# A change to a kernel

A Trainium2 kernel in Tile. Each change is traced through the code before it is run; then its result is given, and at the end why.

## The inputs

From the reference program:

~~~python
D_MODEL = 1024
BATCH = 1
SEQ = 256
DEPTH = 1
EPS = 1e-6
CONV_WIDTH = D_MODEL
CONV_K = 3
GDN_HEADS = 8
GDN_DK = 128
GDN_DV = 128
GDN_CONV_K = 4
GDN_CHUNK = 64
GDN_QK = GDN_HEADS * GDN_DK
GDN_VW = GDN_HEADS * GDN_DV
D_FF = 256 * ((8 * D_MODEL // 3 + 255) // 256)
FFN_CONV_K = 3
IN_SPLITS = (CONV_WIDTH, CONV_WIDTH, CONV_WIDTH, GDN_QK, GDN_QK, GDN_VW, GDN_VW, GDN_HEADS, GDN_HEADS, D_MODEL, D_MODEL)
IN_WIDTH = sum(IN_SPLITS)
ATT_GROUPS = ((128, 1), (512, 4), (2048, 16))
ATT_HEADS_PER_GROUP = 4
ATT_HEADS = ATT_HEADS_PER_GROUP * len(ATT_GROUPS)
ATT_HEAD_DIM = 128
ATT_BLOCK = 128
ATT_W = ATT_HEADS * ATT_HEAD_DIM
ATT_OUT_W = ATT_HEADS_PER_GROUP * ATT_HEAD_DIM
RET_HEADS = 4
RET_QK_DIM = D_MODEL // RET_HEADS
RET_V_DIM = 2 * D_MODEL // RET_HEADS
RET_QK_W = RET_HEADS * RET_QK_DIM
RET_V_W = RET_HEADS * RET_V_DIM
RET_CHUNK = 128
D_FF_2 = 4 * D_MODEL
IN_W = sum(IN_SPLITS_2)
_drawn_inputs = setup_inputs
def setup_inputs(seed=0):
    out = dict(first_inputs(seed))
    for name, value in second_inputs(seed + 1).items():
        if name != "x":
            out[name + "_2"] = value
    return out
def setup_inputs(seed=0):
    import zlib
    import numpy as np
    out = dict(_drawn_inputs(seed))
    spreads = {}
    factors = {'gdn_norm_g': 7.382,
     'norm_ffn_g': 3.359,
     'norm1_g_2': 3.732,
     'q_norm_g_2': 8.0,
     'k_norm_g_2': 8.0,
     'ret_gn_g_2': 21.916,
     'ret_gn_b_2': 21.526,
     'norm2_g_2': 11.662}
    for name, (base, spread) in spreads.items():
        noise = np.random.default_rng([zlib.crc32(name.encode()), seed]).standard_normal(out[name].shape)
        drawn = base * np.exp(spread * noise) if base else spread * noise
        out[name] = jnp.asarray(drawn.astype(out[name].dtype))
    for name, factor in factors.items():
        out[name] = (out[name] * factor).astype(out[name].dtype)
    return out
~~~

## The kernel

This version passes the check below. Parts that the changes do not touch are left out, as marked.

~~~python
import numpy as np
import concourse.bass as bass
import concourse.tile as tile
from concourse import mybir
F32 = mybir.dt.float32
F32R = mybir.dt.float32r
I32 = mybir.dt.int32
AF = mybir.ActivationFunctionType
ALU = mybir.AluOpType
PSUM = bass.MemoryType.PSUM
MUL, ADD, SUB = ALU.mult, ALU.add, ALU.subtract
EPS = 1e-6
T = 256
D = 1024
RAW_BUFS = 3
N_BUCKETS = 14
HL_BUFS = 3
# ... lines 18 to 23 stand in the diff
        self.halves, self.cols, self.delay, self.start = halves, cols, delay, start
def constants():
    p = np.arange(128)
    ident = np.eye(128, dtype=np.float32)
# ... lines 28 to 33 left out
    cst = np.concatenate([ident, tri, neg] + lev + [np.ones((128, 128), np.float32)], axis=1)
# ... lines 35 to 55 left out
def build(tc, A):
    nc = tc.nc
    ACT, DVE, POOL, PE, SP = nc.scalar, nc.vector, nc.gpsimd, nc.tensor, nc.sync
# ... lines 59 to 61 left out
        raw_p = ctx.enter_context(tc.tile_pool(name="raw", bufs=RAW_BUFS))
        hl_p = ctx.enter_context(tc.tile_pool(name="hl", bufs=HL_BUFS))
        c_p = ctx.enter_context(tc.tile_pool(name="cst", bufs=1))
        b_p = ctx.enter_context(tc.tile_pool(name="buck", bufs=1))
        t_p = ctx.enter_context(tc.tile_pool(name="tmp", bufs=2))
# ... lines 67 to 69 left out
        x_p = ctx.enter_context(tc.tile_pool(name="psx", bufs=4, space=PSUM))
        ctx.enter_context(tc.manual_schedule())
        _build(tc, nc, A, ACT, DVE, POOL, PE, SP, raw_p, hl_p, c_p, b_p, t_p, m_p, s_p, d_p, x_p)
def _build(tc, nc, A, ACT, DVE, POOL, PE, SP, raw_p, hl_p, c_p, b_p, t_p, m_p, s_p, d_p, x_p):
# ... lines 74 to 79 left out
    def alloc(shape, dt=F32, what="bk"):
        if not free_tags:
            raise RuntimeError(f"no bucket for {what} at {cur}: {[v[1].name for v in tag_of.values()]}")
        tag = free_tags.pop()
        t = b_p.tile([128] + list(shape), dt, tag=tag, name=nm(what))
        tag_of[id(t)] = (tag, t)
        return t
    def free(*ts):
        for t in ts:
            free_tags.insert(0, tag_of.pop(id(t))[0])
    def tmp(tag, shape=(2, 256), dt=F32, bufs=None):
        return t_p.tile([128] + list(shape), dt, tag=tag, name=nm(tag), **({"bufs": bufs} if bufs else {}))
    def cst(name, shape, dt=F32):
        return c_p.tile(list(shape), dt, tag=name, name=name)
    def psx(shape=(512,)):
        t = x_p.tile([128, 512], F32, tag="x", name=nm("x"))
        return shaped(t, shape)
# ... lines 97 to 105 left out
    def act(out, in_, func, **kw):
        ACT.activation(out=out, in_=in_, func=func, **kw)
    def tt(eng, out, a, b, op):
        eng.tensor_tensor(out=out, in0=a, in1=b, op=op)
    def stt(out, in0, scalar, in1, op0, op1):
        DVE.scalar_tensor_tensor(out=out, in0=in0, scalar=scalar, in1=in1, op0=op0, op1=op1)
    def ts(out, in0, s1, op0, s2=None, op1=None):
        if s2 is None:
            DVE.tensor_scalar(out=out, in0=in0, scalar1=s1, scalar2=None, op0=op0)
        else:
            DVE.tensor_scalar(out=out, in0=in0, scalar1=s1, scalar2=s2, op0=op0, op1=op1)
    def f(ap):
        return ap.bitcast(F32)
    def split_act(hi, lo, src):
        act(hi, src, AF.Copy)
        tt(DVE, lo, src, f(hi), SUB)
    def pts(out, in0, s1, op0, s2=None, op1=None):
        if s2 is None:
# ... lines 124 to 142 stand in the diff
    def c_gdn(j, ft): return p_col(0, 8 + j * 24 + ft)
    def c_a(j, ft): return p_col(0, 104 + j * 8 + ft)
    def c_ffn(j, ft): return p_col(1, j * 44 + ft) if j < 2 else p_col(2, ft)
    def g_mix(ft): return p_col(0, ft)
    def g_ffn(ft): return p_col(1, 88 + ft)
    def g_fin(ft): return p_col(1, 96 + ft)
    def g_n1(ft): return p_col(1, 104 + ft)
# ... lines 150 to 160 left out
        (SP, ACT)[i].dma_start(out=x_tm[:, i, :], in_=xr_d[:, i, :])
    SP.dma_start(out=cm[:, 0, :], in_=A["c_mats"][:, 0:128])
    pr_rows = alloc([3, 128], what="prr")
    def rows(name, pat, t, r0, r1, s0=0):
        src = A[name]
        src = src.rearrange(pat, q=128)
        POOL.dma_start(out=pr_rows[r0:r1, t, :], in_=src[s0:s0 + r1 - r0, :])
# ... lines 168 to 177 left out
    POOL.dma_start(out=pr_rows[44:56, 2, :], in_=A["q_norm_g_2"].rearrange("o f q -> (o f) q"))
    POOL.dma_start(out=pr_rows[56:68, 2, :], in_=A["k_norm_g_2"].rearrange("o f q -> (o f) q"))
# ... lines 180 to 182 left out
    POOL.dma_start(out=adt[:, 0, :], in_=A["gdn_A_log"].rearrange("o h -> (o h)").partition_broadcast(128))
    POOL.dma_start(out=adt[:, 1, :], in_=A["gdn_dt_bias"].rearrange("o h -> (o h)").partition_broadcast(128))
    X = alloc([8, 256], what="X")
    Hh = alloc([8, 256], F32R, "Hh")
    Hl = alloc([8, 256], F32R, "Hl")
    S = {"x": (Hh, Hl)}
    def param_cols(t, n):
        ps = psd((128,))
        PE.transpose(ps[:, 0:n], pr_rows[0:n, t, :], ident[0:n, 0:n])
        act(prm[:, t, 0:n], ps[:, 0:n], AF.Copy)
    def startup():
# ... lines 194 to 200 left out
        DVE.reciprocal(out=r, in_=r)
# ... lines 202 to 211 left out
        for ft2 in range(4):
            ps = psx((2, 256))
            for j in range(2):
                ft = 2 * ft2 + j
                for i in range(2):
                    PE.transpose(ps[:, j, 128 * i:128 * i + 128], junk[:, i, 128 * ft:128 * ft + 128], ident)
            for j in range(2):
                ft = 2 * ft2 + j
                act(Hh[:, ft, :], ps[:, j, :], AF.Copy, scale=g_mix(ft))
# ... lines 221 to 232 stand in the diff
            for j in range(2):
                for i in range(2):
# ... lines 235 to 240 stand in the diff
    def w3(raw, kt, n):
        return raw[:, 0:kt * n].rearrange("p (k n) -> p k n", n=n)
    def load_w(name, k0, kt, c0, n):
        def go(raw):
            src = A[name][k0 * 128:(k0 + kt) * 128, c0:c0 + n] if len(A[name].shape) == 2 else A[name][0, k0 * 128:(k0 + kt) * 128, c0:c0 + n]
            SP.dma_start(out=w3(raw, kt, n), in_=src.rearrange("(k p) n -> p k n", p=128))
        return go
    def three(out, w, wl, xh, xl, first, last):
        PE.matmul(out, lhsT=w, rhs=xh, start=first, stop=False, skip_group_check=True)
        PE.matmul(out, lhsT=w, rhs=xl, start=False, stop=False, skip_group_check=True)
        PE.matmul(out, lhsT=wl, rhs=xh, start=False, stop=last, skip_group_check=True)
    def three_t(out, xh, xl, w, wl, first, last):
        PE.matmul(out, lhsT=xh, rhs=w, start=first, stop=False, skip_group_check=True)
        PE.matmul(out, lhsT=xh, rhs=wl, start=False, stop=False, skip_group_check=True)
        PE.matmul(out, lhsT=xl, rhs=w, start=False, stop=last, skip_group_check=True)
    def fm_job(name, c0, src, evac, k0=0, kt=8, n=256, ps_box=None, last=True, **kw):
        nf = n // 128
        box = ps_box if ps_box is not None else []
        kh = kt // 2
        def mm(H, L, half):
            fresh = not box
            if fresh:
                for _ in range(nf // 2):
                    box.append(psd((2, 256)))
            h3, l3 = w3(H, kh, n), w3(L, kh, n)
            drain(src)
            xh, xl = S[src]
            for k in range(kh):
                kk = half * kh + k
                for j in range(nf):
                    three(box[j // 2][:, j % 2, :], h3[:, k, 128 * j:128 * j + 128], l3[:, k, 128 * j:128 * j + 128],
                          xh[:, kk, :], xl[:, kk, :],
                          fresh and k == 0 and j % 2 == 0, last and kk == kt - 1 and j % 2 == 1)
        jobs.append(Job(load_w(name, k0, kt, c0, n), mm, (lambda: evac(box)) if evac else None, **kw))
    def tm_jobs(name, c0, src, evac, start=(), delay=0):
        box = []
        for half in range(2):
            def mm(H, L, part, half=half):
                if half == 0 and part == 0:
                    box.append(psd())
                    box.append(psd())
                h3, l3 = w3(H, 2, 512), w3(L, 2, 512)
                xh, xl = S[src]
                for k in range(2):
                    for i in range(2):
                        kk = 4 * half + 2 * part + k
                        three_t(box[i], xh[:, kk, 128 * i:128 * i + 128], xl[:, kk, 128 * i:128 * i + 128],
                                h3[:, k, :], l3[:, k, :], kk == 0, kk == 7)
            jobs.append(Job(load_w(name, 4 * half, 4, c0, 512), mm, (lambda: evac(box)) if half else None,
                            delay=delay if half else 0, start=start if half else ()))
# ... lines 291 to 294 left out
    KQ = [alloc([2, 8, 128], what="KQ") for _ in range(2)]
    V = alloc([8, 256], what="V")
    K, Q = ([t[:, w] for t in KQ] for w in range(2))
    def qkv_evac(dst, base, p):
        def go(box):
            ps = box[0]
            w = lambda t, j: c_gdn(t, base + 2 * p + j)
            acc, a2 = tmp("w", bufs=W_BUFS), tmp("w", bufs=W_BUFS)
            for j in range(2):
                act(acc[:, j, :], ps[:, j, :], AF.Copy, scale=w(3, j))
            for j in range(2):
                act(a2[:, j, :], ps[:, j, :], AF.Copy, scale=w(2, j))
            yield
            conv_taps(acc, ps, w, ((1, 2), (0, 3)))
# ... lines 309 to 314 stand in the diff
                    cs = slice(128 * c, 128 * c + 128)
                    tt(POOL, dst[c][:, 2 * p:2 * p + 2, :], acc[:, :, cs], a2[:, :, cs], MUL)
            else:
                tt(POOL, dst[:, 2 * p:2 * p + 2, :], acc, a2, MUL)
        return go
    gd = {}
    def ab_mm(H, L, half):
        ps = psd((256,))
# ... lines 323 to 327 left out
    def ab_evac():
# ... lines 329 to 332 left out
    def gates():
        ps = psx((2, 16))
# ... lines 335 to 338 left out
        bet, xx, na, u, m, s, s2, p, g = (sm(n) for n in ("bet", "sx", "sna", "su", "smx", "ss_", "ss2", "spp", "gg"))
# ... lines 340 to 349 left out
        DVE.reciprocal(out=s, in_=s)
# ... lines 351 to 355 left out
        for k in range(6, -1, -1):
            tt(POOL, fl(p), fl(p), fl(s2), MUL)
            pts(fl(p), fl(p), 1.0 / (2 * k + 1), ADD)
        pts(fl(s), fl(s), -2.0, MUL)
        tt(POOL, fl(p), fl(p), fl(s), MUL)
        tt(POOL, fl(p), fl(p), fl(m), SUB)
# ... lines 362 to 368 stand in the diff
        ps = psx((2, 8))
        for c in range(2):
            PE.matmul(ps[:, c, :], lhsT=tri, rhs=g[:, c, :], start=c == 0, stop=c == 1, skip_group_check=True)
        yield
        ng = cst("ng", [128, 16])
# ... lines 374 to 377 left out
        gam = alloc([16, 128], what="gam")
        for q in range(4):
# ... lines 380 to 385 left out
            for i in range(4):
                u = 4 * q + i
                stt(gam[:, u, :], ps[:, i, :], ng[:, u:u + 1], negm, ADD, ADD)
            if q > 0:
                act(gam[:, 4 * q - 4:4 * q, :], gam[:, 4 * q - 4:4 * q, :], AF.Exp)
        yield
        act(gam[:, 12:16, :], gam[:, 12:16, :], AF.Exp)
# ... lines 393 to 400 stand in the diff
        ks = alloc([2, 8, 128], what="ks")
        gd["ks"] = ks
        gd["sums"] = cst("gsum", [128, 2, 2, 8])
        for c in range(2):
            for half in range(2):
# ... lines 406 to 409 left out
                for i in range(4):
                    h = 4 * half + i
                    jk = tmp("jk", (128,))
                    act(jk, ps[:, i, :], AF.Square, accum_out=gd["sums"][:, 0, c, h:h + 1])
                if c == 0:
                    DVE.tensor_copy(out=ks[:, 0, 4 * half:4 * half + 4, :], in_=ps)
                yield
# ... lines 417 to 466 stand in the diff
            (POOL, ACT)[b % 2].dma_start(out=d1[b].rearrange("u r c -> r u c"), in_=U[bs, :, bs])
        ebd = alloc([2, 32, 32], what="ebd")
        blk, eb = ebd[0:64, 0], ebd[0:64, 1]
        POOL.dma_start(out=blk, in_=d1.rearrange("b u r c -> (b u) r c"))
        def subst():
            ef = eb.rearrange("p r c -> p (r c)")
            POOL.memset(ef, 0.0)
# ... lines 474 to 492 stand in the diff
            for _ in range(3):
                yield
            for dd, dst in ((d3, gd["Dm"]), (d2, gd["Em"])):
                for b in range(4):
                    bs = slice(32 * b, 32 * b + 32)
                    (POOL, ACT)[b % 2].dma_start(out=dst[bs, :, bs], in_=dd[b].rearrange("u r c -> r u c"))
            free(ebd)
            for _ in range(2):
# ... lines 501 to 522 stand in the diff
            hops += [[(1, q)] for q in range(4)] if lv < 1 else [[(1, 0), (1, 1)], [(1, 2), (1, 3)]]
            for hop in hops:
                got = []
                for st, q in hop:
                    sl = slice(4 * q, 4 * q + 4)
# ... lines 528 to 541 left out
                for st, sl, ps, pd in got:
                    if st == 0:
                        tt(DVE, P[:, sl, :], ps, lev_m[lv].unsqueeze(1).to_broadcast([128, 4, 128]), MUL)
                    else:
# ... lines 546 to 552 stand in the diff
        neg_e = cst("neg_e", [128, 8])
        POOL.tensor_scalar(out=neg_e, in0=gd["eg"][:, 1, :], scalar1=-1.0, scalar2=None, op0=MUL)
        for c in range(2):
            if c == 1:
                qs = alloc([8, 128], what="qs")
# ... lines 558 to 580 left out
            for half in range(2):
# ... lines 582 to 592 left out
                if c == 0:
                    DVE.tensor_copy(out=St[:, 4 * half:4 * half + 4, :], in_=pS)
                    act(dst, po, AF.Copy)
                else:
                    tt(DVE, dst, po, qs[:, 4 * half:4 * half + 4, :], ADD)
                for i in range(4):
                    h = 4 * half + i
# ... lines 600 to 607 stand in the diff
        POOL.tensor_scalar(out=sof, in0=sof, scalar1=1.0 / 128, scalar2=EPS, op0=MUL, op1=ADD)
        yield
        rsqrt(fo, sof, 16)
        tt(POOL, fo, fo, rqs, MUL)
# ... lines 612 to 621 left out
        for h2 in range(4):
# ... lines 623 to 627 left out
            t = tmp("w", bufs=W_BUFS)
            sl = slice(2 * h2, 2 * h2 + 2)
            stt(t, ps, g_gdn, zs[:, sl, :], MUL, MUL)
            split_act(Oh[:, sl, :], Ol[:, sl, :], t)
        free(o, zs)
# ... lines 633 to 640 stand in the diff
            bc["cg"] = tmp("keep")
            act(bc["cg"], box[0], AF.Copy)
            yield
        return go
    def xv_evac(p):
        def go(box):
            u = tmp("w", bufs=W_BUFS)
            tt(DVE, u, box[0], bc["cg"], MUL)
            acc = tmp("keep")
# ... lines 650 to 655 left out
    def bg_evac(p):
        def go(box):
# ... lines 658 to 662 left out
            sl = slice(2 * p, 2 * p + 2)
            split_act(S["ya"][0][:, sl, :], S["ya"][1][:, sl, :], u)
        return go
    def conv_jobs(p):
# ... lines 667 to 678 stand in the diff
                S["Y"] = alloc([8, 256], what="Y")
            act(S["Y"][:, 2 * p:2 * p + 2, :], box[0], AF.Copy)
            if p == 3:
                free(*S["ya"])
# ... lines 683 to 720 left out
    def yb_evac(p):
        def go(box):
            if p == 0:
                S["mix"] = (alloc([8, 256], F32R, "mxh"), alloc([8, 256], F32R, "mxl"))
            sl = slice(2 * p, 2 * p + 2)
            u = tmp("w", bufs=W_BUFS)
            tt(DVE, u, box[0], S["gb"][:, sl, :], MUL)
# ... lines 728 to 754 stand in the diff
                S[out_key] = (alloc([8, 256], F32R, "nh"), alloc([8, 256], F32R, "nl"))
                nrm["acc"] = cst("nacc", [128, 2, 256])
            oh, ol = S[out_key]
            sl = slice(2 * p, 2 * p + 2)
            x = S["X"]
            if p < 3:
                tt(DVE, x[:, sl, :], x[:, sl, :], box[0], ADD)
            for j in range(2):
                ft = 2 * p + j
# ... lines 764 to 768 left out
            for j in range(2):
                ft = 2 * p + j
                stt(ol[:, ft, :], x[:, ft, :], gcol(ft), f(oh[:, ft, :]), MUL, SUB)
            if p == 0:
                act(nrm["acc"], x[:, sl, :], AF.Square)
# ... lines 774 to 797 stand in the diff
    def up_evac(m, gate):
        def go(box):
            base = 2 * m + (0 if gate else 22)
            u = tmp("w", bufs=W_BUFS)
            tt(DVE, u, box[0], S["rb"].to_broadcast([128, 2, 256]), MUL)
            acc = tmp("w", bufs=W_BUFS)
            for j in range(2):
# ... lines 805 to 812 stand in the diff
                ff["gs", m] = gs
                tt(POOL, gs, acc, sg, MUL)
            else:
                while ("gs", m) not in ff:
                    yield
# ... lines 818 to 825 stand in the diff
                ff[m] = (mh, ml)
        return go
    def down_job(m):
        def mm(H, L, k):
            if m == 0 and k == 0:
                ff["acc"] = [psx((2, 256)) for _ in range(4)]
            mh, ml = ff[m]
            for ft in range(8):
                three(ff["acc"][ft // 2][:, ft % 2, :], H[:, 128 * ft:128 * ft + 128], L[:, 128 * ft:128 * ft + 128],
                      mh[:, k, :], ml[:, k, :], m == 0 and k == 0 and ft % 2 == 0, m == 10 and k == 1 and ft % 2 == 1)
        jobs.append(Job(load_w("w_down", 2 * m, 2, 0, 1024), mm, x2_evac if m == 10 else None,
                        start=(norm_two,) if m == 10 else ()))
    def x2_evac():
# ... lines 839 to 911 stand in the diff
            if w == 0 and g == 0:
                at["q01"], at["qk2"] = alloc([2, 2, 512], what="q01"), alloc([2, 2, 512], what="qk2")
                at["bias"] = [alloc([8, 256], what="bi"), alloc([8, 256], what="bi")]
                SP.dma_start(out=at["bias"][0], in_=A["c_bias"][:, 0:8, :])
                SP.dma_start(out=at["bias"][1][:, 0:4, :], in_=A["c_bias"][:, 8:12, :])
                SP.dma_start(out=at["bias"][1][:, 4:8, :], in_=A["c_dec"])
                rt["dec"] = at["bias"][1][:, 4:8, :]
                at["ss"] = cst("ass", [128, 2, 2, 12])
            if w == 1 and g == 0:
                at["k01"] = alloc([2, 2, 512], what="k01")
            dst = at[("q01", "k01")[w]][:, g] if g < 2 else at["qk2"][:, w]
            at[w, g] = dst
            for i in range(2):
                act(dst[:, i, :], box[i], AF.Copy, scale=S["r12"][:, i:i + 1])
            yield
            for i in range(2):
                for h in range(4):
                    jk = tmp("jk", (128,))
                    act(jk, dst[:, i, 128 * h:128 * h + 128], AF.Square, accum_out=at["ss"][:, w, i, 4 * g + h:4 * g + h + 1])
        return go
# ... lines 932 to 943 left out
    def att_t():
# ... lines 945 to 949 left out
        gqk = cst("gqk", [128, 12])
        tt(POOL, gqk, prm[:, 2, 44:56], prm[:, 2, 56:68], MUL)
        pts(gqk, gqk, 128 ** -0.5, MUL)
        for g in range(3):
            for i in range(2):
# ... lines 955 to 962 stand in the diff
            for w in range(2):
                at["T", w, g] = at["T01"][w][:, 4 * g:4 * g + 4, :] if g < 2 else at["T2"][:, w]
# ... lines 965 to 980 left out
    def att_main():
# ... lines 982 to 1069 left out
        oa = (oab[:, 0], oab[:, 1])
        for h2 in range(2):
            sl = slice(2 * h2, 2 * h2 + 2)
            split_act(oa[0][:, sl, :], oa[1][:, sl, :], at["oa"][:, sl, :])
# ... lines 1074 to 1082 stand in the diff
    def rqk_evac(key, p):
        def go(box):
            if p == 0:
                rt[key] = alloc([8, 256], what=key)
            tt(DVE, rt[key][:, 2 * p:2 * p + 2, :], box[0], S["rb"].to_broadcast([128, 2, 256]), MUL)
# ... lines 1088 to 1100 left out
    def ret_main():
        mv = cst("rmv", [128, 8, 2])
        rs_ = {}
        def scores(h):
            ps = psx((3, 128))
            q, k = rt["qr"], rt["kr"]
            for kk in range(2):
                ft = 2 * h + kk
                PE.matmul(ps[:, 0:2, :].rearrange("p a b -> p (a b)"), lhsT=k[:, ft, 0:128], rhs=q[:, ft, :], start=kk == 0, stop=False, skip_group_check=True)
            for kk in range(2):
                ft = 2 * h + kk
# ... lines 1112 to 1155 left out
        orr = [(alloc([8, 256], F32R, "orh"), alloc([8, 256], F32R, "orl")) for _ in range(2)]
# ... lines 1157 to 1161 left out
        def out_split(h):
            for j2, t in enumerate(rs_.pop(("g", h))):
                ft0 = 4 * h + 2 * j2
                oh, ol = orr[ft0 // 8]
# ... lines 1166 to 1189 left out
            if h > 0:
                out_split(h - 1)
        yield
# ... lines 1193 to 1198 stand in the diff
        def go(box):
            if p == 0:
                S["gr"] = []
            if p % 4 == 0:
                S["gr"].append(alloc([8, 256], what="gr"))
# ... lines 1204 to 1240 left out
    def pb_evac(p):
        def go(box):
# ... lines 1243 to 1250 left out
            if p == 3:
                free(S["sa"], S["sb"], *S["or0"], *S["or1"])
        return go
    for p in range(4):
        box = []
# ... lines 1256 to 1263 stand in the diff
        DVE.reciprocal(out=r2, in_=r2)
        S["r2"] = r2
        xt = alloc([2, 1024], what="xt")
        S["xt"] = xt
        for p in range(4):
            ps = psd((2, 256))
# ... lines 1270 to 1309 left out
    down2_job(15)
    def drain(key):
        while key not in S:
# ... lines 1313 to 1319 stand in the diff
    def do_load(n):
        if n < len(jobs):
            raws[n] = raw_p.tile([128, 2048], F32, tag="raw", name=nm("raw"))
            jobs[n].load(raws[n])
    def do_split(n):
# ... lines 1325 to 1327 left out
        H = hl_p.tile([128, 1024], F32R, tag="H", name=nm("H"))
        L = hl_p.tile([128, 1024], F32R, tag="L", name=nm("L"))
        c = jobs[j].cols
        split_act(H[:, 0:c], L[:, 0:c], raws[j][:, h * c:h * c + c])
        hls[n] = (H, L)
# ... lines 1333 to 1342 stand in the diff
                    auxes.append((s(), ()))
    for n in range(RAW_BUFS):
        do_load(n)
        if n == 0:
            SP.dma_start(out=cm[:, 1:6, :].rearrange("p a b -> p (a b)"), in_=A["c_mats"][:, 128:768])
# ... lines 1348 to 1352 left out
    for n in range(N + 4):
        cur[0] = n
        if 1 <= n <= N:
            j, h = units[n - 1]
            if h == jobs[j].halves - 1 and jobs[j].evac:
                pend.append((n + jobs[j].delay, jobs[j]))
        for it in list(pend):
# ... lines 1360 to 1373 stand in the diff
       "w_up_2", "w_down_2"]
def kernel(**inputs):
    import concourse.bacc as bacc
    from concourse.bass_utils import run_bass_kernel_spmd
    nc = bacc.Bacc("TRN2", target_bir_lowering=False, num_devices=1)
    arrays, A = {}, {}
    given = {n: np.ascontiguousarray(inputs[n]) for n in INS}
    given.update(constants())
    for n, a in given.items():
        arrays[f"in_{n}_dram"] = a
        A[n] = nc.dram_tensor(f"in_{n}_dram", a.shape, mybir.dt.from_np(a.dtype), kind="ExternalInput").ap()
    A["out"] = nc.dram_tensor("out_0_dram", (1, T, D), F32, kind="ExternalOutput").ap()
# ... lines 1386 to 1389 left out
~~~

## The check

Each version is built for the chip and then run in the instruction-level simulator with its race detector on. The run must end, and the outputs must be finite and agree with the reference within bounds. A version can fail by a data race, a semaphore race, a deadlock, NaN or inf, wrong values, a read of memory that it has not written, or a refusal by the build. The simulator fills memory that was never written with NaN and refuses most reads of bytes that still belong to an earlier tile. Tile gives a tile its slot at its first write; tiles of one tag take their slots in the order in which the code first writes them, while other ready work may be reordered; a deadlock over slots is found when the kernel is built.

## Change 1, to the kernel above

~~~diff
--- before.py
+++ after.py
@@ -18,6 +18,9 @@
 W_BUFS = 7
 N_WARM = 6
 NEG = -1.0e30
+SUB_W = 12
+DG, DV, DQ = 1, 0, 3
+AT_Y = 4
 class Job:
     def __init__(self, load, mm, evac, halves=2, cols=1024, delay=0, start=()):
         self.load, self.mm, self.evac = load, mm, evac
@@ -124,19 +127,31 @@
             POOL.tensor_scalar(out=out, in0=in0, scalar1=s1, scalar2=None, op0=op0)
         else:
             POOL.tensor_scalar(out=out, in0=in0, scalar1=s1, scalar2=s2, op0=op0, op1=op1)
-    def rsqrt(y, v, n, steps=3):
+    def rsqrt(y, v, n, steps=3, dve=False):
         a = tmp(f"nw{n}", (n,))
         DVE.tensor_scalar(out=y.bitcast(I32), in0=v.bitcast(I32), scalar1=-0.5, scalar2=float(0x5F3759DF), op0=MUL, op1=ADD)
         for _ in range(steps):
+            if dve:
+                tt(DVE, a, y, y, MUL)
+                stt(a, a, -0.5, v, MUL, MUL)
+                stt(y, a, 1.5, y, ADD, MUL)
+                continue
             tt(POOL, a, y, y, MUL)
             tt(POOL, a, a, v, MUL)
             pts(a, a, -0.5, MUL, 1.5, ADD)
             tt(POOL, y, y, a, MUL)
+    def dump(name, ap):
+        if name in ("unit", "aux"):
+            if "log" in A:
+                A["log"](nc, name, ap)
+        elif "d_" + name in A:
+            SP.dma_start(out=A["d_" + name], in_=ap)
     cm = cst("cmats", [128, 6, 128])
     ident, tri, negm = cm[:, 0, :], cm[:, 1, :], cm[:, 2, :]
     lev_m = [cm[:, 3 + i, :] for i in range(2)]
     ones = cm[:, 5, :]
     prm = cst("prm", [128, 3, 128])
+    gg = cst("ggc", [128, 8])
     PR0 = {"norm_mix": 0, "gdn_conv": 8, "conv_a": 104}
     def p_col(t, r):
         return prm[:, t, r:r + 1]
@@ -221,12 +236,15 @@
             for j in range(2):
                 ft = 2 * ft2 + j
                 stt(Hl[:, ft, :], ps[:, j, :], g_mix(ft), f(Hh[:, ft, :]), MUL, SUB)
+        dump("Hh", f(Hh))
+        dump("Hl", f(Hl))
         free(junk, warm)
     def startup_rest():
         yield
         yield
         param_cols(1, 121)
         param_cols(2, 100)
+        tt(POOL, gg, prm[:, 1, 96:104], prm[:, 1, 104:112], MUL)
         for ft2 in range(4):
             yield
             ps = psx((2, 256))
@@ -235,6 +253,7 @@
                     PE.transpose(ps[:, j, 128 * i:128 * i + 128], x_tm[:, i, 128 * (2 * ft2 + j):128 * (2 * ft2 + j) + 128], ident)
             yield
             act(X[:, 2 * ft2:2 * ft2 + 2, :], ps, AF.Copy)
+        dump("X", X)
         free(x_tm, pr_rows)
     jobs = []
     auxes = []
@@ -309,6 +328,8 @@
             yield
             tt(POOL, acc[:, :, 1:256], acc[:, :, 1:256], a2[:, :, 0:255], ADD)
             yield
+            yield
+            yield
             act(a2, acc, AF.Sigmoid)
             if isinstance(dst, list):
                 for c in range(2):
@@ -362,7 +383,9 @@
         for c in range(2):
             tt(POOL, g[:, c, :], p[:, c, :], nA[:, 0, :], MUL)
         yield
+        yield
         yield from gdn_decay()
+        yield from gdn_main()
     def gdn_decay():
         g = gd["g"]
         yield
@@ -393,8 +416,13 @@
         gd["gam"] = gam
     def ch(t, h, c):
         return t[:, h, 128 * c:128 * c + 128]
+    def q_ok():
+        gd["q_ok"] = True
+        return
+        yield
     def v_ok():
         gd["v_ok"] = True
+        dump("V", V)
         return
         yield
     def gdn_keys():
@@ -417,50 +445,38 @@
     def gdn_main():
         ks, sums = gd["ks"], gd["sums"]
         kt0, St = ks[:, 0], ks[:, 1]
-        for w, src in ((1, Q),):
-            for c in range(2):
-                for half in range(2):
-                    ps = psx((4, 128))
-                    for i in range(4):
-                        PE.transpose(ps[:, i, :], src[c][:, 4 * half + i, :], ident)
-                    yield
-                    for i in range(4):
-                        h = 4 * half + i
-                        jk = tmp("jk", (128,))
-                        act(jk, ps[:, i, :], AF.Square, accum_out=sums[:, w, c, h:h + 1])
-        sflat = sums.rearrange("p a b c -> p (a b c)")
-        rr = cst("grr", [128, 32])
-        ts(sflat, sflat, EPS, ADD)
-        rsqrt(rr, sflat, 32)
+        rr = cst("grr", [128, 2, 16])
+        sk, sq = (sums[:, w].rearrange("p b c -> p (b c)") for w in range(2))
+        rk, rq = rr[:, 0, :], rr[:, 1, :]
         srk = cst("srk", [128, 16])
         bk2 = cst("bk2", [128, 16])
         rqs = cst("rqs", [128, 16])
-        while "gam" not in gd:
-            yield
+        dump("g", gd["g"])
+        dump("bet", gd["bet"])
         betf = gd["bet"].rearrange("p c h -> p (c h)")
-        tt(POOL, srk, sflat[:, 0:16], rr[:, 0:16], MUL)
-        tt(POOL, bk2, rr[:, 0:16], rr[:, 0:16], MUL)
+        ts(sk, sk, EPS, ADD)
+        rsqrt(rk, sk, 16)
+        tt(POOL, srk, sk, rk, MUL)
+        tt(POOL, bk2, rk, rk, MUL)
         tt(POOL, bk2, bk2, betf, MUL)
-        POOL.tensor_scalar(out=rqs, in0=rr[:, 16:32], scalar1=128 ** -0.5, scalar2=None, op0=MUL)
         U = alloc([16, 128], what="U")
-        AT = alloc([16, 128], what="AT")
         gam = gd["gam"]
         for q in range(4):
-            p1, p2 = psx((4, 128)), psx((4, 128))
+            p1 = psx((4, 128))
             for i in range(4):
                 u = 4 * q + i
                 c, h = u // 8, u % 8
                 PE.matmul(p1[:, i, :], lhsT=K[c][:, h, :], rhs=K[c][:, h, :], start=i == 0, stop=i == 3, skip_group_check=True)
-                PE.matmul(p2[:, i, :], lhsT=K[c][:, h, :], rhs=Q[c][:, h, :], start=i == 0, stop=i == 3, skip_group_check=True)
             yield
             sl = slice(4 * q, 4 * q + 4)
             tt(DVE, U[:, sl, :], p1, gam[:, sl, :], MUL)
-            tt(DVE, AT[:, sl, :], p2, gam[:, sl, :], MUL)
             tt(POOL, U[:, sl, :], U[:, sl, :], bk2[:, sl].unsqueeze(2).to_broadcast([128, 4, 128]), MUL)
         dec0 = cst("dec0", [128, 8])
         DVE.tensor_copy(out=dec0.unsqueeze(2), in_=gam[:, 0:8, 127:128])
         tt(DVE, dec0, dec0, bk2[:, 0:8], MUL)
-        free(gam, KQ[0])
+        dump("U", U)
+        dump("bk2", bk2)
+        dump("srk", srk)
         d1, d2, d3 = (s_p.tile([4, 16, 32, 32], F32, tag=f"scr{i}", name=f"scr{i}") for i in range(3))
         for b in range(4):
             bs = slice(32 * b, 32 * b + 32)
@@ -474,19 +490,18 @@
             POOL.memset(ef[:, 0:1024:33], 1.0)
             for _ in range(3):
                 yield
+            def step(eng, i):
+                w = 32 - i
+                t = tmp("bt", (256,))[0:64, 0:i * w].rearrange("p (r c) -> p r c", c=w)
+                tt(eng, t, blk[:, 0:i, i:i + 1].to_broadcast([64, i, w]), eb[:, i:i + 1, i:32].to_broadcast([64, i, w]), MUL)
+                tt(eng, eb[:, 0:i, i:32], eb[:, 0:i, i:32], t, SUB)
             for i in range(31, 0, -1):
-                t = tmp("bt", (256,))[0:64, 0:i * (32 - i)].rearrange("p (r c) -> p r c", c=32 - i)
-                tt(POOL, t, blk[:, 0:i, i:i + 1].to_broadcast([64, i, 32 - i]),
-                   eb[:, i:i + 1, i:32].to_broadcast([64, i, 32 - i]), MUL)
-                tt(POOL, eb[:, 0:i, i:32], eb[:, 0:i, i:32], t, SUB)
-                if i % 4 == 0:
-                    yield
-                if i == 16:
-                    gd["Em"], gd["Dm"] = alloc([16, 128], what="Em"), alloc([16, 128], what="Dm")
-                    POOL.memset(gd["Em"], 0.0)
-                    POOL.memset(gd["Dm"], 0.0)
-            yield
-            yield
+                step(POOL, i)
+            for _ in range(SUB_W):
+                yield
+            gd["Em"], gd["Dm"] = alloc([16, 128], what="Em"), alloc([16, 128], what="Dm")
+            POOL.memset(gd["Dm"], 0.0)
+            POOL.memset(gd["Em"], 0.0)
             DVE.tensor_copy(out=blk, in_=eb.rearrange("p r c -> p c r"))
             for dd, sb in ((d3, blk), (d2, eb)):
                 POOL.dma_start(out=dd.rearrange("b u r c -> (b u) r c"), in_=sb)
@@ -501,22 +516,37 @@
                 yield
             gd["sub_ok"] = True
         auxes.append((subst(), ()))
-        vh = alloc([16, 128], what="vh")
-        while "v_ok" not in gd:
-            yield
+        while "q_ok" not in gd:
+            yield
+        dump("KQ0", KQ[0])
+        dump("KQ1", KQ[1])
+        for c in range(2):
+            for half in range(2):
+                ps = psx((4, 128))
+                for i in range(4):
+                    PE.transpose(ps[:, i, :], Q[c][:, 4 * half + i, :], ident)
+                yield
+                for i in range(4):
+                    h = 4 * half + i
+                    jk = tmp("jk", (128,))
+                    act(jk, ps[:, i, :], AF.Square, accum_out=sums[:, 1, c, h:h + 1])
+        AT = alloc([16, 128], what="AT")
         for q in range(4):
-            c, half = q // 2, q % 2
-            ps = psx((4, 128))
-            for i in range(4):
-                PE.transpose(ps[:, i, :], ch(V, 4 * half + i, c), ident)
-            yield
+            p2 = psx((4, 128))
             for i in range(4):
                 u = 4 * q + i
-                act(vh[:, u, :], ps[:, i, :], AF.Copy, scale=srk[:, u:u + 1])
-        free(V)
+                c, h = u // 8, u % 8
+                PE.matmul(p2[:, i, :], lhsT=K[c][:, h, :], rhs=Q[c][:, h, :], start=i == 0, stop=i == 3, skip_group_check=True)
+            yield
+            sl = slice(4 * q, 4 * q + 4)
+            tt(DVE, AT[:, sl, :], p2, gam[:, sl, :], MUL)
+        free(gam, KQ[0])
+        dump("AT", AT)
         while "sub_ok" not in gd:
             yield
         Em, Dm = gd["Em"], gd["Dm"]
+        dump("Em0", Em)
+        dump("Dm0", Dm)
         P = alloc([16, 128], what="P")
         for lv in range(2):
             hops = [[(0, 0), (0, 1)], [(0, 2), (0, 3)]]
@@ -546,7 +576,21 @@
                         tt(DVE, Em[:, sl, :], Em[:, sl, :], ps, SUB)
                         if pd is not None:
                             tt(DVE, Dm[:, sl, :], Dm[:, sl, :], pd, SUB)
+        dump("Em", Em)
         free(P, Dm, U)
+        vh = alloc([16, 128], what="vh")
+        while "v_ok" not in gd:
+            yield
+        for q in range(4):
+            c, half = q // 2, q % 2
+            ps = psx((4, 128))
+            for i in range(4):
+                PE.transpose(ps[:, i, :], ch(V, 4 * half + i, c), ident)
+            yield
+            for i in range(4):
+                u = 4 * q + i
+                act(vh[:, u, :], ps[:, i, :], AF.Copy, scale=srk[:, u:u + 1])
+        free(V)
         y = alloc([2, 8, 128], what="y")
         o = alloc([16, 128], what="o")
         so = cst("so", [128, 2, 8])
@@ -600,8 +644,12 @@
                     jk = tmp("jk", (128,))
                     act(jk, o[:, 8 * c + h, :], AF.Square, accum_out=so[:, c, h:h + 1])
         free(y, qs, vh, AT, Em, ks, KQ[1])
+        dump("o", o)
         sof = so.rearrange("p c h -> p (c h)")
         fo = cst("fo", [128, 16])
+        ts(sq, sq, EPS, ADD)
+        rsqrt(rq, sq, 16)
+        POOL.tensor_scalar(out=rqs, in0=rq, scalar1=128 ** -0.5, scalar2=None, op0=MUL)
         yield
         tt(POOL, sof, sof, rqs, MUL)
         tt(POOL, sof, sof, rqs, MUL)
@@ -633,8 +681,9 @@
         S["ob"] = (Oh, Ol)
     for p in range(4):
         fm_job("w_in", 4096 + 256 * p, "x", qkv_evac(K, 8, p), start=(gdn_keys,) if p == 3 else ())
+    jobs.append(Job(load_w("w_in", 0, 8, 7168, 128), ab_mm, ab_evac, halves=1, start=(gates,)))
     for p in range(4):
-        fm_job("w_in", 3072 + 256 * p, "x", qkv_evac(Q, 0, p), start=(gdn_main,) if p == 3 else ())
+        fm_job("w_in", 3072 + 256 * p, "x", qkv_evac(Q, 0, p), start=(q_ok,) if p == 3 else ())
     bc = {}
     def cg_evac(p):
         def go(box):
@@ -667,12 +716,10 @@
         fm_job("w_in", 1024 + 256 * p, "x", cg_evac(p))
         fm_job("w_in", 2048 + 256 * p, "x", xv_evac(p))
         fm_job("w_in", 256 * p, "x", bg_evac(p))
-    jobs.append(Job(load_w("w_in", 0, 8, 7168, 128), ab_mm, ab_evac, halves=1, start=(gates,)))
-    conv_jobs(0)
+    for p in range(4):
+        conv_jobs(p)
     for p in range(4):
         fm_job("w_in", 5120 + 256 * p, "x", qkv_evac(V, 16, p), start=(v_ok,) if p == 3 else ())
-    for p in range(1, 4):
-        conv_jobs(p)
     def ya_evac(p):
         def go(box):
             if p == 0:
@@ -728,27 +775,29 @@
             tt(DVE, u, u, S["Y"][:, sl, :], ADD)
             yield
             split_act(S["mix"][0][:, sl, :], S["mix"][1][:, sl, :], u)
+            if p == 0:
+                dump("Y", S["Y"])
+                dump("obh", f(S["ob"][0]))
             if p == 3:
                 free(S["gb"], S["Y"], *S["ob"])
         return go
     for p in range(4):
         fm_job("w_b_out", 256 * p, "ob", yb_evac(p))
     nrm = {}
-    def sum_cols(acc, n):
-        ps = psx((2,))
-        for i in range(2):
-            for j in range(2):
-                PE.matmul(ps[:, i:i + 1], lhsT=acc[:, j, 128 * i:128 * i + 128], rhs=ones[:, 0:1],
-                          start=i == 0 and j == 0, stop=i == 1 and j == 1, skip_group_check=True)
-        return ps
+    def sum_cols(tiles):
+        n = len(tiles)
+        ps = psx((n, 2))
+        for a, acc in enumerate(tiles):
+            for i in range(2):
+                PE.matmul(ps[:, a, i:i + 1], lhsT=acc[:, 128 * i:128 * i + 128], rhs=ones[:, 0:1],
+                          start=a + i == 0, stop=a + i == n, skip_group_check=True)
+        return ps.rearrange("p a b -> p (a b)")
     def bcast_rows(cols):
-        dg = tmp("dg", (2, 128), bufs=1)
-        for i in range(2):
-            ts(dg[:, i, :], ident, cols[:, i:i + 1], MUL)
         ps = psx((2, 128))
         for i in range(2):
-            PE.matmul(ps[:, i, :], lhsT=ones, rhs=dg[:, i, :], start=i == 0, stop=i == 1, skip_group_check=True)
-        return ps
+            PE.matmul(ps[:, i, :], lhsT=cols[:, i:i + 1].to_broadcast([128, 128]), rhs=ident, start=i == 0, stop=i == 1,
+                      skip_group_check=True)
+        return ps.rearrange("p a b -> p (a b)")
     def res_evac(p, key, gcol, out_key):
         def go(box):
             if p == 0:
@@ -774,24 +823,32 @@
             else:
                 sq = tmp("w", bufs=W_BUFS)
                 act(sq, x[:, sl, :], AF.Square)
-                tt(POOL, nrm["acc"], nrm["acc"], sq, ADD)
+                if p < 3:
+                    tt(POOL, nrm["acc"], nrm["acc"], sq, ADD)
+                    if p == 2:
+                        tt(POOL, nrm["acc"][:, 0, :], nrm["acc"][:, 0, :], nrm["acc"][:, 1, :], ADD)
+                else:
+                    tt(DVE, sq[:, 0, :], sq[:, 0, :], sq[:, 1, :], ADD)
+                    tt(DVE, sq[:, 0, :], sq[:, 0, :], nrm["acc"][:, 0, :], ADD)
+                    nrm["last"] = sq[:, 0, :]
             if p == 3:
                 free(*S[key])
         return go
     S["X"] = X
     def norm_rows():
-        yield
-        ps = sum_cols(nrm["acc"], 2)
-        yield
+        dump("x1", X)
+        yield
+        ps = sum_cols([nrm["last"]])
+        yield "early"
         v = tmp("sv", (2,))
         ts(v, ps, 1.0 / D, MUL, EPS, ADD)
         r = tmp("sr", (2,))
-        rsqrt(r, v, 2)
+        rsqrt(r, v, 2, dve=True)
         yield
         ps = bcast_rows(r)
-        yield
+        yield "early"
         S["rb"] = cst("rb", [128, 1, 256])
-        act(S["rb"], ps.rearrange("p a b -> p (a b)").unsqueeze(1), AF.Copy)
+        act(S["rb"], ps.unsqueeze(1), AF.Copy)
     for p in range(4):
         fm_job("w_o", 256 * p, "mix", res_evac(p, "mix", g_ffn, "xf"), start=(norm_rows,) if p == 3 else ())
     ff = {}
@@ -805,8 +862,9 @@
                 ts(acc[:, j, :], u[:, j, :], c_ffn(2, base + j), MUL)
             yield
             conv_taps(acc, u, lambda t, j: c_ffn(t, base + j), ((1, 1), (0, 2)))
+            yield
+            yield
             if gate:
-                yield
                 sg = tmp("w", bufs=W_BUFS)
                 act(sg, acc, AF.Sigmoid)
                 gs = tmp("keep")
@@ -818,8 +876,6 @@
                 md = tmp("w", bufs=W_BUFS)
                 tt(POOL, md, ff.pop(("gs", m)), acc, MUL)
                 yield
-                if m < 10:
-                    yield
                 mh = m_p.tile([128, 2, 256], F32R, tag="mh", name=nm("mh"))
                 ml = m_p.tile([128, 2, 256], F32R, tag="ml", name=nm("ml"))
                 split_act(mh, ml, md)
@@ -839,73 +895,81 @@
         free(*S["xf"])
         S["x2"] = (alloc([8, 256], F32R, "x2h"), alloc([8, 256], F32R, "x2l"))
         oh, ol = S["x2"]
-        sqa, sqb = nrm["acc"], cst("naccb", [128, 2, 256])
-        nrm["accb"] = sqb
+        sqs = [[], []]
+        sl = lambda p: slice(2 * p, 2 * p + 2)
+        def add(p):
+            tt(DVE, X[:, sl(p), :], X[:, sl(p), :], ff["acc"][p], ADD)
+        def hi(p):
+            for ft in (2 * p, 2 * p + 1):
+                act(oh[:, ft, :], X[:, ft, :], AF.Copy, scale=gg[:, ft:ft + 1])
+        def lo(p):
+            for ft in (2 * p, 2 * p + 1):
+                stt(ol[:, ft, :], X[:, ft, :], gg[:, ft:ft + 1], f(oh[:, ft, :]), MUL, SUB)
+        def square(p):
+            a, b = tmp("w", bufs=W_BUFS), tmp("w", bufs=W_BUFS)
+            act(a, X[:, sl(p), :], AF.Square)
+            for j in range(2):
+                act(b[:, j, :], X[:, 2 * p + j, :], AF.Square, scale=g_fin(2 * p + j))
+            for q, (eng, t) in enumerate(((DVE, a), (POOL, b))):
+                if p > 0:
+                    tt(eng, sqs[q][0], sqs[q][0], t, ADD)
+                else:
+                    sqs[q].append(t)
+                if p == 3:
+                    tt(eng, sqs[q][0][:, 0, :], sqs[q][0][:, 0, :], sqs[q][0][:, 1, :], ADD)
+        add(0)
+        hi(0)
+        add(1)
+        lo(0)
+        yield
+        hi(1)
+        add(2)
+        lo(1)
+        yield
+        hi(2)
+        add(3)
+        lo(2)
+        yield
+        hi(3)
+        lo(3)
+        yield
         for p in range(4):
-            sl = slice(2 * p, 2 * p + 2)
-            x1 = tmp("w", bufs=W_BUFS)
-            tt(DVE, x1, X[:, sl, :], ff["acc"][p], ADD)
-            for j in range(2):
-                act(X[:, 2 * p + j, :], x1[:, j, :], AF.Copy, scale=g_fin(2 * p + j))
-            for j in range(2):
-                act(oh[:, 2 * p + j, :], X[:, 2 * p + j, :], AF.Copy, scale=g_n1(2 * p + j))
-            for j in range(2):
-                ft = 2 * p + j
-                stt(ol[:, ft, :], X[:, ft, :], g_n1(ft), f(oh[:, ft, :]), MUL, SUB)
-            if p == 0:
-                tt(POOL, sqa, x1, x1, MUL)
-            else:
-                tt(POOL, x1, x1, x1, MUL)
-                tt(POOL, sqa, sqa, x1, ADD)
-            yield
-        for p in range(4):
-            sl = slice(2 * p, 2 * p + 2)
-            if p == 0:
-                act(sqb, X[:, sl, :], AF.Square)
-            else:
-                s2 = tmp("w", bufs=W_BUFS)
-                act(s2, X[:, sl, :], AF.Square)
-                tt(POOL, sqb, sqb, s2, ADD)
-        yield
+            square(p)
+            yield
+        nrm["sq"] = [q[0][:, 0, :] for q in sqs]
     def norm_two():
-        yield
-        yield
-        pa, pb = sum_cols(nrm["acc"], 2), sum_cols(nrm["accb"], 2)
-        yield
-        v = tmp("sv", (2,))
-        ts(v, pa, 1.0 / D, MUL, EPS, ADD)
-        r1 = tmp("sr", (2,))
-        pbs = tmp("pbs", (2,))
-        DVE.tensor_copy(out=pbs, in_=pb)
-        rsqrt(r1, v, 2)
-        v2 = tmp("sv", (2,))
-        tt(POOL, v2, r1, r1, MUL)
-        tt(POOL, v2, v2, pbs, MUL)
-        pts(v2, v2, 1.0 / D, MUL, EPS, ADD)
-        yield
-        ps = bcast_rows(r1)
-        r12 = cst("r12", [128, 2])
-        rsqrt(r12, v2, 2)
-        tt(POOL, r12, r12, r1, MUL)
-        S["r12"] = r12
-        yield
-        rb1 = cst("rb1", [128, 1, 256])
-        act(rb1, ps.rearrange("p a b -> p (a b)").unsqueeze(1), AF.Copy)
-        yield
-        ps = bcast_rows(r12)
+        while "sq" not in nrm:
+            yield
+        ps = sum_cols(nrm["sq"])
+        yield "early"
+        v = tmp("sw", (4,))
+        ts(v[:, 0:2], ps[:, 0:2], 1.0 / D, MUL, EPS, ADD)
+        ts(v[:, 2:4], v[:, 0:2], EPS, MUL)
+        stt(v[:, 2:4], ps[:, 2:4], 1.0 / D, v[:, 2:4], MUL, ADD)
+        r = cst("r12", [128, 4])
+        rsqrt(r, v, 4, dve=True)
+        S["r12"] = r[:, 2:4]
+        yield
+        yield
+        ps = bcast_rows(r[:, 0:2])
+        yield
+        rb1 = cst("rb1", [128, 256])
+        act(rb1, ps, AF.Copy)
+        ps = bcast_rows(r[:, 2:4])
         yield
         S["rb"] = cst("rb", [128, 1, 256])
-        act(S["rb"], ps.rearrange("p a b -> p (a b)").unsqueeze(1), AF.Copy)
-        for p in range(4):
-            sl = slice(2 * p, 2 * p + 2)
-            tt(POOL, X[:, sl, :], X[:, sl, :], rb1.to_broadcast([128, 2, 256]), MUL)
-            yield
+        act(S["rb"], ps.unsqueeze(1), AF.Copy)
+        for ft in range(8):
+            stt(X[:, ft, :], X[:, ft, :], g_fin(ft), rb1, MUL, MUL)
+            yield
+        dump("xr", X)
     for m in range(11):
         for gate in (True, False):
-            fm_job("w_up", (0 if gate else 2816) + 256 * m, "xf", up_evac(m, gate), delay=(3 if gate else 1) if m == 0 else 0)
-        if m > 0:
+            fm_job("w_up", (0 if gate else 2816) + 256 * m, "xf", up_evac(m, gate), delay=(DG if gate else DV) if m == 0 else 0)
+        if 0 < m < 9:
             down_job(m - 1)
-    down_job(10)
+    for m in (8, 9, 10):
+        down_job(m)
     at, rt = {}, {}
     def qk_evac(w, g):
         def go(box):
@@ -955,8 +1019,8 @@
                 k = at[1, g]
                 tt(POOL, k[:, i, :].rearrange("p (h d) -> p h d", d=128), k[:, i, :].rearrange("p (h d) -> p h d", d=128),
                    rs[:, 1, i, 4 * g:4 * g + 4].unsqueeze(2).to_broadcast([128, 4, 128]), MUL)
-        yield
-        yield
+        for _ in range(AT_Y):
+            yield
         at["T01"] = [alloc([8, 256], what="qT"), alloc([8, 256], what="kT")]
         at["T2"] = alloc([2, 4, 256], what="T2")
         for g in range(3):
@@ -1074,9 +1138,10 @@
         free(at["v2oa"])
         S["oa"] = oa
         at["oab"] = oab
+        dump("oa", f(oa[0]))
     for w in range(2):
         for g in range(3):
-            tm_jobs("w_in_2", 1536 * w + 512 * g, "x2", qk_evac(w, g), delay=5 if w == 0 and g == 0 else 1 if w == 0 and g == 1 else 0,
+            tm_jobs("w_in_2", 1536 * w + 512 * g, "x2", qk_evac(w, g), delay=DQ if w == 0 and g == 0 else 0,
                     start=(att_t,) if w == 1 and g == 2 else ())
     for g in range(3):
         tm_jobs("w_in_2", 3072 + 512 * g, "x2", v_evac(g), start=(att_main,) if g == 2 else ())
@@ -1193,6 +1258,8 @@
         out_split(3)
         free(rt["o", 0], rt["o", 1], *S["gr"])
         S["or0"], S["or1"] = orr
+        dump("or0", f(orr[0][0]))
+        dump("or1", f(orr[1][0]))
     for h in range(4):
         tm_jobs("w_in_2", 6656 + 512 * h, "x2", vr_evac(h), start=(ret_main,) if h == 3 else ())
     def gr_evac(p):
@@ -1256,8 +1323,9 @@
         fm_job("w_proj_b_2", 256 * p, "or0", None, k0=0, ps_box=box, last=False)
         fm_job("w_proj_b_2", 256 * p, "or1", pb_evac(p), k0=8, ps_box=box)
     def fin_norm():
-        yield
-        ps = sum_cols(nrm["acc"], 2)
+        dump("x3", X)
+        yield
+        ps = sum_cols([nrm["last"]])
         yield
         r2 = cst("r2", [128, 2])
         ts(r2, ps, 1.0 / D, MUL, EPS, ADD)
@@ -1313,7 +1381,7 @@
             stalls.append((cur[0], key))
             adv(evs)
             adv(auxes)
-    stalls, cur = [], [0]
+    stalls, cur, early = [], [0], {}
     units = [(j, h) for j, jb in enumerate(jobs) for h in range(jb.halves)]
     N = len(units)
     raws, hls = {}, {}
@@ -1333,10 +1401,12 @@
         if h == jobs[j].halves - 1:
             raws.pop(j)
             do_load(j + RAW_BUFS)
-    def adv(gens):
+    def adv(gens, tops=False):
         for gq in list(gens):
+            if tops and not early.get(id(gq[0])):
+                continue
             try:
-                next(gq[0])
+                early[id(gq[0])] = next(gq[0])
             except StopIteration:
                 gens.remove(gq)
                 for s in gq[1]:
@@ -1360,14 +1430,19 @@
             if it[0] <= n:
                 pend.remove(it)
                 evs.append((it[1].evac(), it[1].start))
+        adv(auxes, True)
         adv(evs)
         do_split(n + HL_BUFS - 1)
         adv(evs)
         if n < N:
             j, h = units[n]
+            dump("unit", (n, j, h))
             jobs[j].mm(*hls.pop(n), h)
+            dump("aux", (n, j, h))
         adv(auxes)
     assert not evs and not pend and not auxes, (evs, pend, auxes)
+    if stalls:
+        print("STALLS", stalls)
 INS = ["x", "norm_mix_g", "w_in", "conv_a_w", "gdn_conv_w", "gdn_A_log", "gdn_dt_bias", "gdn_norm_g", "w_a_out",
        "w_b_out", "w_o", "norm_ffn_g", "w_up", "ffn_conv_w", "w_down", "norm_final_g", "norm1_g_2", "w_in_2",
        "q_norm_g_2", "k_norm_g_2", "ret_gn_g_2", "ret_gn_b_2", "w_proj_a_2", "w_proj_b_2", "w_out_2", "norm2_g_2",
~~~

### Trace

**Step 1. The hunks in order.**
- Constants `SUB_W`, `DG, DV, DQ`, `AT_Y`: yield counts and delays.
- `rsqrt(dve=True)`, `dump`, new tile `gg` [128,8], written in `startup_rest`.
- `qkv_evac`: two more yields.
- `gates` runs `gdn_main` inline; new `q_ok`.
- `gdn_main`: `rk` early, `AT` and `vh` later, `rq`/`rqs` last; `subst` allocates `Em`, `Dm` after 12 yields.
- Job order: K, ab, Q, conv 0..3, V.
- `sum_cols`, `bcast_rows` (broadcast `lhsT`), both tag `x`.
- `res_evac`: `nrm["last"]`, a `w` tile; `norm_rows` yields "early".
- `up_evac` yields; `x2_evac`, `norm_two` rewritten (`w`, `sw`, `r12` [128,4], `rb1`).
- `down_job` 8, 9, 10 at the end (`mh`, `ml`); new delays.
- `adv(tops)`, `early`, a print.

**Step 2. `dump`.** `A` holds no `d_` name and no `log`, so nothing is emitted. The arguments (`gd["g"]`, `S["Y"]`, `f(S["ob"][0])`) exist where they are evaluated.

**Step 3. Arithmetic.** The DVE Newton step gives a = y², a = (−0.5a)·v, y = (a+1.5)·y, equal to the Pool form. The old `r12` was r1·(r1²·pb/D+EPS)^−½ = (pb/D+EPS·v0)^−½. The new `v[:, 2:4]` is `ps[:, 2:4]/D + EPS*v[:, 0:2]`, the same quantity, with `b` = (X·g_fin)². `oh` = X·`gg` with `gg` = columns 96:104 times 104:112, that is g_fin·g_n1; `param_cols(1, 121)` writes both just before. The final `stt` gives X·g_fin·`rb1`. The values match.

**Step 4. PSUM flags.** In `sum_cols` with n=2 the pairs (a,i) write columns 0, 1, 2, 3, and `start` holds only for (0,0). The Trainium skill ("PSUM — Partial Sum Buffer") states that the first flag clears the bits of the whole bank and that a later matmul overwrites where bits are clear. Its warning asks for disjoint columns, which these are. `stop` falls on (1,1); for n=1 on (0,1). Each DVE reader has one PSUM input.

**Step 5. `bcast_rows`.** out[m,n] = Σk cols[k]·ident[k,n] = cols[n], as the old `ones`·diag gave. The operand is fp32 in SBUF, 128×128, dim 0 steps partitions, the column step is 0. The Trainium skill ("TensorE: Matmul & The Clock Gate") gives a column-step range of −1,023 to 1,024 for the fast weight load, which fp32 does not use. Whether the build accepts step 0 for an fp32 weight, the Trainium skill does not say; this stays a possible refusal. Both printed callers take the flattened [128,256] result.

**Step 6. Is `S["rb"]` set before the first `up_evac`?** Let n0 be the step where `res_evac(3)` starts; its yield is left out. The old `norm_rows` set `rb` at its fifth advance, n0+4 at the earliest, and the gate ran at n0+2+3 before `adv(auxes)`; so `res_evac(3)` ends within n0. New: n0 first yield; n0+1 `sum_cols`, "early"; n0+2 top `rsqrt`, bottom `bcast_rows`, "early"; n0+3 top writes `rb`. The gate is due at n0+2+`DG` = n0+3, and `adv(auxes, True)` precedes `adv(evs)`. No slack, yet the order is right.

**Step 7. `x2` and `r12`.** With n1 the start of `x2_evac`, two advances per step write ft 0–3 in n1 and ft 4–7 in n1+1. The matmuls read kk 0,1 at n1, 2,3 at n1+1, 6,7 at n1+3, always after the write. Squares run at n1+2 and n1+3; the ninth advance at n1+4 sets `nrm["sq"]`. `sum_cols` follows at n1+4, `S["r12"]` at the top of n1+5. `qk_evac(0,0)` is due at n1+4+3 = n1+7, and g=1 at n1+8, after `at["q01"]` exists. The four `ff["acc"]` banks are read by n1+1, before `sum_cols` needs a bank of `x`.

**Step 8. Tag `w`, 7 slots.** `square` makes 8 tiles. Do they exhaust the tag? a0 and b0 live until `sum_cols`; a1, b1 end at their adds, which depend on no later tile. Tile draws slots from the free ones, so b3 takes a released slot. `nrm["last"]` ends at its `sum_cols`. Overlapping `qkv_evac` calls hold four tiles.

**Step 9. `mh`/`ml`.** Let k2 be the first unit of `down_job(8)`. The value evac of m=10 starts at k2 and reaches `split_act` at its fifth advance, k2+2, after both halves of down 8 (k2, k2+1). Live tiles are 8 and 9, then 9 and 10. The old code also wrote `mh[m]` before the last half of down m−1; the pool likely has at least two slots, but its `bufs` is left out. `ff[10]` is read at k2+4.

**Step 10. `sk` before its read.** With k the ab unit, K's last evac ends at k+2 and `gdn_keys` starts there; its four Square groups end by k+5 with the printed yields, k+9 with one more per trip. `gates` starts no earlier than k+1 and passes five printed yields, reaching `ts(sk, sk, EPS, ADD)` at k+6 or later. On printed yields the writes come first; the others are left out. `sq` is written after `q_ok` and read at the end. `rqs` is written directly before its first printed read; lines 558 to 592 are left out.

**Step 11. Buckets, 14.** At `AT`: X, Hh, Hl, KQ0, KQ1, V, ks, gam, U, ebd, AT and two `ya` make 13. `free(gam, KQ[0])` follows the last `p2` reader four steps on, while `Em`, `Dm` come some fifteen steps after `subst` starts: 13 again. `P` replaces `ebd`; `Y` can make 14. Further allocations are left out, so no excess is shown.

**Step 12. `subst`.** `bt` needs i·(32−i): 31 at i=31, 256 at i=16, 31 at i=1, within 256. The removed yields carried no waits; Tile orders the Pool chain by its tiles, and both memsets precede the DMAs into `Dm`, `Em`.

**Step 13. Weighing.** No fault is certain on the printed lines. The possible ones rank as a refusal of the step-0 `lhsT`, then a bucket shortage at 14, then an early read of `sk`. The riskiest new access is the read of `S["rb"]` at n0+3, closed by `adv(auxes, True)` standing before `adv(evs)`. The version is expected to pass.

Verdict before the run: it passes the check (chance of passing: 66 in 100).

### Result

The version passed the check.

## Why change 1 passed

A near version deadlocked:

~~~text
DeadlockException: Deadlock detected!
Tile gg_625 (needed by I-741, InstTensorTensor from kernel.py::111) is waiting for a slot of tag 'gg' (without tag= or offset=, a tile's tag is its name) of pool 'cst' (bufs=1); all of that tag's slots are held by gg_86.
Tile raw117_893 (needed by I-894, InstDMACopy from kernel.py::266) is waiting for a slot of tag 'raw' of pool 'raw' (bufs=3); all of that tag's slots are held by raw103_804, raw76_587, raw90_695.
If the tiles on a line above must be live at the same time, raise bufs= for their tag or give some of them another tag.
  line 1469, in kernel: with tile.TileContext(nc) as tc:
~~~

From that version to this one (the hunks that bear on the fault; 12 others are left out):

~~~diff
--- before.py
+++ after.py
@@ -151,5 +152,5 @@
     ones = cm[:, 5, :]
     prm = cst("prm", [128, 3, 128])
-    gf2, gg = cst("gf2", [128, 8, 2]), cst("gg", [128, 8])
+    gg = cst("ggc", [128, 8])
     PR0 = {"norm_mix": 0, "gdn_conv": 8, "conv_a": 104}
     def p_col(t, r):
~~~

The easiest place to break was the tag of the new constant. `cst(name, shape)` passes `tag=name` to the pool `cst`, which has `bufs=1`. `gates` makes a tile named `"gg"` through `sm(n)`; the body of `sm` is left out, but the message shows two tiles of tag 'gg' in that pool.

The near version wrote `cst("gg", [128, 8])`. The build reported `gg_625` waiting for the one slot of tag 'gg', held by `gg_86`. The message does not name the roles: `gg_86` is likely the new constant and `gg_625` the tile of `gates`. In the printed code the constant is written in `startup_rest` and read only in `x2_evac` (`hi`, `lo`), which comes after `gdn_decay` has read `g`; the near version's own readers of it are not printed. The slot cannot be released before the second tile needs it, and the wait on `raw` likely follows from that stall. The build gave no program.

The rule comes from the code and the message: with one slot per tag, two tiles that are live together need different tags. `gg = cst("ggc", [128, 8])` keeps it right; the kernel before the change had no such constant.

The read of `S["rb"]` holds because `adv(auxes, True)` stands before `adv(evs)`. The broadcast `lhsT` in `bcast_rows` was built and simulated; on a chip it is not run.

The trace in hindsight. No step decided the main risk: step 1 lists "new tile `gg`" and step 3 checks its values, but neither compares its tag `"ggc"` with the `"gg"` made in `gates`. Steps 3, 4, 6 and 7 recount correctly and close the arithmetic, the PSUM flags and the order of `rb` and `r12`. The result settles three doubts: the build accepts the step-0 `lhsT` (chip not run), 14 buckets suffice, and `sk` is written before its read. Steps 6, 9, 10 and 11 rested on left-out lines (the yield of `res_evac`, the `bufs` of `m_p`, yields in `gates` and `gdn_keys`, further allocations).

To carry over. When a change adds a tile to a pool with `bufs=1` whose tag is the tile's name, compare the new name with every name already given to that pool, helpers included, and check whether the two lifetimes overlap.
